# A change to a kernel

A Trainium2 kernel in raw Bass. Each change is traced through the code before it is run; then its result is given, and at the end why.

## The inputs

From the reference program:

~~~python
D_MODEL = 2048
BATCH = 1
SEQ = 256
DEPTH = 1
HEAD_DIM = 128
N_ATTN_HEADS = 8
ATTN_WIDTH = N_ATTN_HEADS * HEAD_DIM
CONV_CHANNELS = D_MODEL - ATTN_WIDTH
CONV_GROUPS = 8
MIX_WIDTH = ATTN_WIDTH + CONV_CHANNELS
IN_COLS = 3 * ATTN_WIDTH + 2 * CONV_CHANNELS
MOBA_BLOCK = 256
MOBA_TOPK = 3
Q_CHUNK = 64
CONV_WIDTH = 31
D_FF = 4 * D_MODEL
RMS_EPS = 1e-6
LN_EPS = 1e-5
DEPTH_2 = 2
GRID_W = 64
CTX_LEN = 256
HALF_DIM = HEAD_DIM // 2
AXIS_FREQS = HEAD_DIM // 4
ROPE_THETA = 10000.0
N_HEADS_A = 8
N_KV_A = 2
N_HEADS_B = 8
N_KV_B = 2
G_A = N_HEADS_A // N_KV_A
G_B = N_HEADS_B // N_KV_B
Q_BLOCK = 128
WINDOW = 128
BAND = Q_BLOCK + 2 * WINDOW
ATTN_SCALE = HEAD_DIM ** -0.5
NEG_INF = -1e30
Q_W = (N_HEADS_A + N_HEADS_B) * HEAD_DIM
KV_A_W = N_KV_A * HEAD_DIM
KV_B_W = N_KV_B * HEAD_DIM
KV_W = 2 * KV_A_W + 2 * KV_B_W
ATTN_WIDTH_2 = Q_W
EVEN_IN = Q_W + KV_W + ATTN_WIDTH_2
POOL_WIDTH = D_MODEL
POOL_SIZES = (2, 4, 8, 16)
N_POOL_GROUPS = len(POOL_SIZES)
EPS = 1e-6
def setup_inputs(seed=0):
    out = dict(first_inputs(seed))
    for name, value in second_inputs(seed + 1).items():
        if name != "x":
            out[name + "_2"] = value
    return out
def setup_inputs(seed=0):
    import zlib
    import numpy as np
    out = dict(_drawn_inputs(seed))
    spreads = {}
    factors = {'g_mix_pre': 2.945,
     'b_glu': 3.598,
     'ln_conv_g': 3.406,
     'ln_conv_b': 4.214,
     'g_mix_post': 3.649,
     'g_ffn_pre': 4.186,
     'g_ffn_post': 4.714,
     'ev_mod_b_2': 3.235,
     'ev_pre_g_2': 5.105,
     'ev_post_g_2': 22.478,
     'ev_q_norm_2': 8.0,
     'ev_k_norm_2': 8.0,
     'ev_sink_2': 8.0,
     'od_mod_b_2': 4.494,
     'od_pre_g_2': 4.745,
     'od_post_g_2': 23.053,
     'od_pool_scale_2': 3.255}
    for name, (base, spread) in spreads.items():
        noise = np.random.default_rng([zlib.crc32(name.encode()), seed]).standard_normal(out[name].shape)
        drawn = base * np.exp(spread * noise) if base else spread * noise
        out[name] = __import__('jax').numpy.asarray(drawn.astype(out[name].dtype))
    for name, factor in factors.items():
        out[name] = (out[name] * factor).astype(out[name].dtype)
    return out
~~~

## The kernel

This version passes the check below. Parts that the changes do not touch are left out, as marked.

~~~python
import math
from contextlib import ExitStack
import numpy as np
import concourse.bass as bass
import concourse.mybir as mybir
F32 = mybir.dt.float32
F32R = mybir.dt.float32r
ACT = mybir.ActivationFunctionType
ALU = mybir.AluOpType
AX = mybir.AxisListType
P = 128
T = 256
TT = T // P
D = 2048
KT = D // P
BW = 512
NBLK = D // BW
STEPS = 8
KPS = KT // STEPS
SLOTS = 4
FT = BW // P
# ... lines 22 to 24 left out
TAPS = 31
PAD = TAPS - 1
SCALE = HD ** -0.5
RMS_EPS = 1e-6
LN_EPS = 1e-5
POOL_PAD = 16
# ... lines 31 to 38 left out
BLOCK, ACC = {}, {}
_b = _a = 0
for _name, _nb, _na in PRODUCTS:
    BLOCK[_name], ACC[_name] = _b, _a
# ... lines 43 to 51 left out
MOD_VECTORS = dict(MOD_UNITS)
# ... lines 53 to 71 left out
NORM_TMP0 = {2: 0, 3: KT // 2, 4: KT // 2 + KT}
R0, R1, R2, R3, SCRATCH = 0, 4096, 8192, 10240, 11264
HPAD = T + PAD
UPAD = T + 2 * POOL_PAD
def build_program(nc, io, out):
# ... lines 77 to 81 left out
    with ExitStack() as ctx:
        def sb(name, shape, dt=F32):
            return ctx.enter_context(nc.sbuf_tensor(name, shape, dt))
        def sem(name):
            return ctx.enter_context(nc.semaphore(name))
# ... lines 87 to 90 left out
        mod_sum = sb("mod_sum", [P, 2, D])
        a_hi = sb("a_hi", [P, KT, T], F32R)
        a_lo = sb("a_lo", [P, KT, T], F32R)
        b_hi = sb("b_hi", [P, KT, T], F32R)
        b_lo = sb("b_lo", [P, KT, T], F32R)
        scratch = sb("scratch", [P, SCRATCH])
        cols = sb("cols", [P, NCOLS])
        ident = sb("ident", [P, P])
        ones = sb("ones", [P, P])
# ... lines 100 to 105 left out
        mod_cols = sb("mod_cols", [P, 8, KT])
        root_one = sb("root_one", [P, 1])
# ... lines 108 to 112 left out
        norm_s = sb("norm_s", [P, 8])
# ... lines 114 to 116 left out
        EV_GATE, EV_SHIFT, EV_SHIFT_C, EV_SCALE, EV_SCALE_C, OD_SHIFT, OD_SCALE, OD_GATE = range(8)
        acc = [ctx.enter_context(nc.psum_tensor(f"acc{i}", [P, 1024], F32)) for i in range(2)]
        aux = ctx.enter_context(nc.psum_tensor("aux", [P, 4, 512], F32))
        h_dram = nc.dram_tensor("h_spill", (T, D), F32, kind="Internal").ap()
        def view(off, *shape):
            n = math.prod(shape)
            v = scratch[:, off:off + n]
            if len(shape) == 2:
                v = v.rearrange("p (a b) -> p a b", a=shape[0])
            elif len(shape) == 3:
                v = v.rearrange("p (a b c) -> p a b c", a=shape[0], b=shape[1])
            return v
        Y = view(R0, TT, D)
# ... lines 130 to 147 left out
        conv_y = mod_sum[:, 1, :].rearrange("p (c t) -> p c t", c=CONV_TILES)
        conv_sq = view(R1, CONV_TILES, T)
        ff_sum = Y
        relu = view(R2, FT, T)
        hid = view(R2 + FT * T, FT, T)
        q_T = view(R0, 16, T)
# ... lines 154 to 161 stand in the diff
        v_stage2 = view(R2 + 1536, 4, HD)
        z_gate = view(R2 + 2048, FT, T)
        score2 = [aux[:, 0:2, :].rearrange("p a n -> p (a n)"), acc[1][:, :]]
        gated = view(R2, FT, T)
        mod_tmp = view(R2 + 2048, 4, T)
        silu_g = view(R0, KT, T)
        u_pad = view(R2, FT, UPAD)
# ... lines 169 to 182 left out
        step_done = sem("step_done")
        acc_free = sem("acc_free")
# ... lines 185 to 191 left out
        x_in = sem("x_in")
# ... lines 193 to 197 left out
        ssq_ready = sem("ssq_ready")
# ... lines 199 to 202 left out
        tr_done = sem("tr_done")
        norm_hi = sem("norm_hi")
        norm_tmp = sem("norm_tmp")
        rstd_row = sem("rstd_row")
        rstd_ready = sem("rstd_ready")
        a_ready = sem("a_ready")
# ... lines 209 to 224 left out
        exp_done = sem("exp_done")
# ... lines 226 to 246 left out
        q_tr = sem("q_tr")
        q_T_ready = sem("q_T_ready")
# ... lines 249 to 259 left out
        row_ready = sem("row_ready")
        out_done = sem("out_done")
        def span(i, n):
# ... lines 263 to 269 stand in the diff
        def _(sp):
            def load_block(b, w, row_tile, column):
                for q in range(4):
                    sp.wait_ge(split_done, 8 * b + 2 * q + 2)
                    sp.dma_start(raw[:, q], w[:, row_tile(4 * q), column]).then_inc(raw_in[q], 16)
            def rows(first=0):
                return lambda k: slice(first + k, first + k + 4)
            for tt in range(TT):
                sp.dma_start(X[:, tt, :], io["x"][tt * P:(tt + 1) * P, :]).then_inc(x_first[tt], 16)
            sp.dma_start(ident[:], io["ident"]).then_inc(const_in, 16)
# ... lines 280 to 292 left out
            for u, (column, quarter) in enumerate(OUT_UNITS):
# ... lines 294 to 299 left out
                if u == 11:
                    sp.wait_ge(conv_ready, 8)
                    sp.dma_start(X, tok(io["x"])).then_inc(x_in, 16)
# ... lines 303 to 352 left out
        def _(pool):
            nc.gpsimd.memset(ones[:], 1.0).then_inc(ones_ready, 1)
# ... lines 355 to 386 left out
            def stage_q(h, par):
                if not isinstance(h, int) or h >= 2:
                    pool.wait_ge(scores, HEAD2 + h - 1)
                nc.gpsimd.tensor_copy(q_stage2[:, par, :], q_T[:, span(h, 1), :].rearrange("p a t -> p (a t)")).then_inc(q_staged, 1)
            def head_slots(i, slots, loads=True):
                for j in slots:
                    stage_q(4 * i + j + 1, (j + 1) % 2)
                    if j == 0:
                        pool.wait_ge(pv_done, HEAD2 + 4 * i + 2)
# ... lines 396 to 402 stand in the diff
            head_slots(3, range(3), False)
            for half in range(2):
                load_half("od_scale", "od", 1, KT - 1, half)
            first_loads("od_gate", "od", 2, "od_scale")
            load_mod("od_gate", "od", 2, 1, KT)
        @block.scalar
        def _(act):
            def split_hi(b, steps):
                for s in steps:
                    act.wait_ge(step_done, 8 * b + s + 1)
                    if s % 2 == 0:
                        act.wait_ge(raw_in[s // 2], 16 * (b + 1))
                    nc.scalar.activation(w_hi[:, s % SLOTS], raw[:, s // 2, KPS * (s % 2):KPS * (s % 2) + KPS, :],
                                         ACT.Copy).then_inc(hi_ready, 1)
            def run_ahead(b):
                split_hi(b, range(4, 8))
                split_hi(b + 1, range(4))
# ... lines 420 to 422 left out
            def block_done(b):
                act.wait_ge(step_done, 4 + 8 * (b + 1))
            def sums_of_squares(src, product, tiles=range(TT)):
                for tt in tiles:
                    nc.scalar.activation(product[:, tt, :], src[:, tt, :], ACT.Square, accum_out=norm_s[:, tt:tt + 1]).then_inc(ssq_ready, 1)
            def load_root():
                nc.scalar.activation(root_one[:], ones[:, 0:1], ACT.Sqrt)
            def root(n):
                act.wait_ge(var_ready, n + 1)
                nc.scalar.activation(norm_s[:, 4:6], norm_s[:, 2:4], ACT.Sqrt).then_inc(std_ready, 1)
            def norm_scaled(m, scale, hi, pairs):
                for j in pairs:
                    act.wait_ge(tr_done, KT // 2 * m + j + 1)
                    for k in (2 * j, 2 * j + 1):
                        nc.scalar.activation(hi[:, k, :], norm_bank(m, k), ACT.Copy, scale=scale[:, k:k + 1]).then_inc(norm_hi, 1)
            def pair_modulated(m, scale, shift, hi, pairs):
                for j in pairs:
                    act.wait_ge(tr_done, KT // 2 * m + j + 1)
                    for k in (2 * j, 2 * j + 1):
                        if j % 2:
                            nc.scalar.activation(hi[:, k, :], norm_bank(m, k), ACT.Identity, bias=shift[:, k:k + 1],
                                                 scale=scale[:, k:k + 1]).then_inc(norm_hi, 1)
                        else:
                            if m > 2 or k > 3:
                                act.wait_ge(a_ready, KT * m + 2 * j - 2)
                            nc.scalar.activation(mod_tmp[:, k % 4, :], norm_bank(m, k), ACT.Identity, bias=shift[:, k:k + 1],
                                                 scale=scale[:, k:k + 1]).then_inc(norm_tmp, 1)
# ... lines 450 to 469 stand in the diff
                for tt in range(TT):
                    nc.scalar.activation(junk[:, tt, :], acc[par][:, BW * tt:BW * (tt + 1)], ACT.Square,
                                         accum_out=ssq_part[:, tt, span(i, 1)]).then_inc(y_squared, 1)
            def residual_squares(columns):
                for c in columns:
                    for tt in range(TT):
                        act.wait_ge(h_ready, TT * c + tt + 1)
                        nc.scalar.activation(Y[:, tt, BW * c:BW * (c + 1)], X[:, tt, BW * c:BW * (c + 1)], ACT.Square,
                                             accum_out=ssq_part[:, tt, c:c + 1]).then_inc(ssq_ready, 1)
# ... lines 479 to 498 left out
            for i in range(2):
# ... lines 500 to 505 left out
                for f in range(FT):
                    e = nc.scalar.activation(sig[:, f, :], acc[0][:, T * f:T * (f + 1)], ACT.Sigmoid,
                                             bias=col("b_glu", 8 + 4 * i + f))
# ... lines 509 to 541 left out
            def head_slot1(m):
# ... lines 543 to 546 left out
                if m < HEADS:
                    act.wait_ge(neg_max, m + 1)
                    for tt in range(TT):
                        e = nc.scalar.activation(prob1[:, p, tt, :], score1[p][:, T * tt:T * (tt + 1)], ACT.Exp,
                                                 bias=soft[:, p, 2 + tt:3 + tt], scale=SCALE, accum_out=soft[:, p, 4 + tt:5 + tt])
                    e.then_inc(exp_done, 1)
                    act.wait_ge(inv_ready, m + 1)
                    for tt in range(TT):
                        nc.scalar.activation(prob1[:, p, tt, :], prob1[:, p, tt, :], ACT.Copy,
                                             scale=soft[:, p, tt:tt + 1]).then_inc(prob_ready, 1)
# ... lines 557 to 577 left out
            for k in range(CONV_TILES + 1):
                if k < CONV_TILES:
                    nc.scalar.activation(conv_sq[:, k, :], conv_y[:, k, :], ACT.Silu, bias=col("ln_b", k),
                                         scale=col("ln_g", k)).then_inc(conv_sq_ready, 1)
# ... lines 582 to 657 left out
            def first_pairs(m, block, scale, shift):
                pair_modulated(m, scale, shift, a_hi, range(4))
                split_hi(block, [4])
                pair_modulated(m, scale, shift, a_hi, [4])
                split_hi(block, [5])
                pair_modulated(m, scale, shift, a_hi, [5, 6])
                split_hi(block, [6])
                pair_modulated(m, scale, shift, a_hi, [7])
                split_hi(block, [7])
            first_pairs(2, b + 1, mod_cols[:, EV_SCALE, :], mod_cols[:, EV_SHIFT, :])
# ... lines 668 to 719 stand in the diff
                nc.scalar.activation(prob_T2[:, 2 * half:2 * half + 2, :], aux[:, 2, :].rearrange("p (k t) -> p k t", t=T),
                                     ACT.Copy).then_inc(prob_T_ready, 1)
            def head_read(h):
                act.wait_ge(pv_done, HEAD2 + h + 3)
                nc.scalar.activation(q_T[:, span(h, 1), :], aux[:, 3, 0:T].rearrange("p (a t) -> p a t", a=1),
                                     ACT.Copy).then_inc(head_out, 1)
            def z_silu(i):
# ... lines 727 to 729 left out
                nc.scalar.activation(z_gate, acc[0][:, :].rearrange("p (f t) -> p f t", f=FT), ACT.Silu).then_inc(acc_free, 1)
            def z_round(i):
                act.wait_ge(z_mul, i + 1)
                nc.scalar.activation(b_hi[:, span(4 * i, FT), :], q_T[:, span(4 * i, FT), :], ACT.Copy).then_inc(z_hi, 1)
            def head_slots(i, windowed, first=False):
                for j in range(4):
                    h = 4 * i + j
                    p = j % 2
                    ahead = Z + i + (j >= 2), (2 * j + 4) % STEPS
# ... lines 739 to 744 left out
                    act.wait_ge(neg_max, HEAD2 + h + 1)
                    for tt in range(TT):
                        e = nc.scalar.activation(prob2[:, p, tt, :], score2[p][:, 512 * tt:512 * (tt + 1)], ACT.Exp,
                                                 bias=soft[:, p, 2 + tt:3 + tt], scale=SCALE,
                                                 accum_out=soft[:, p, 4 + tt:5 + tt])
                    if windowed:
# ... lines 751 to 756 stand in the diff
                        z_round(i - 1)
                    split_hi(ahead[0], [ahead[1] + 1])
            head_slots(0, False, True)
            head_slots(1, False)
# ... lines 761 to 768 left out
            def gate_row(g):
                for j in range(4):
                    act.wait_ge(row_sum, 4 * g + j + 1)
                    nc.scalar.activation(grow[:, BW * j:BW * (j + 1)], aux[:, j, :], ACT.Copy).then_inc(row_ready, 1)
# ... lines 773 to 792 left out
            def u_round(g):
                act.wait_ge(u_pooled, g + 1)
                nc.scalar.activation(b_hi[:, FT * g:FT * (g + 1), :], pooled, ACT.Copy).then_inc(u_hi, 1)
# ... lines 796 to 835 left out
        def _(dve):
# ... lines 837 to 841 left out
            def split_lo(b, steps):
                for s in steps:
                    dve.wait_ge(hi_ready, 8 * b + s + 1)
                    nc.vector.tensor_tensor(w_lo[:, s % SLOTS], raw[:, s // 2, KPS * (s % 2):KPS * (s % 2) + KPS, :],
                                            w_hi[:, s % SLOTS].bitcast(F32), ALU.subtract).then_inc(split_done, 1)
            def run_ahead(b, between=None):
                for m in range(4):
                    split_lo(b + (m >= 2), (4, 5) if m == 0 else (6, 7) if m == 1 else (0, 1) if m == 2 else (2, 3))
                    if between:
                        between(m)
# ... lines 852 to 875 left out
            def halves(unit, h0, n):
                for h in range(h0, h0 + n):
                    mod_step(unit, h // 2, h % 2)
            def three(unit, kt0):
                return lambda m: halves(unit, 2 * kt0 + (0, 2, 3, 5)[m], (2, 1, 2, 1)[m])
            def each(unit, h0, counts):
                return lambda m: halves(unit, h0 + sum(counts[:m]), counts[m])
# ... lines 883 to 907 left out
            def mean_eps(n, total, result, meanwhile=None):
                nc.vector.tensor_scalar(norm_s[:, 2:4], total, 1.0 / D, RMS_EPS, ALU.mult, ALU.add).then_inc(var_ready, 1)
                if meanwhile:
                    meanwhile()
                dve.wait_ge(std_ready, n + 1)
                link(nc.vector.reciprocal(result, norm_s[:, 4:6]))
            def token_diagonals():
                for tt in range(TT):
                    nc.vector.tensor_scalar(token_diag[:, tt, :], ident[:], norm_s[:, 6 + tt:7 + tt], None,
                                            ALU.mult).then_inc(scale_ready, 1)
            def norm_scaled(m, scale, hi, lo, pairs):
                for j in pairs:
                    dve.wait_ge(norm_hi, KT * m + 2 * j + 2)
                    for k in (2 * j, 2 * j + 1):
                        nc.vector.scalar_tensor_tensor(lo[:, k, :], norm_bank(m, k), scale[:, k:k + 1],
                                                       hi[:, k, :].bitcast(F32), ALU.mult, ALU.subtract).then_inc(a_ready, 1)
            def pair_modulated(m, scale, shift, hi, lo, pairs):
                for j in pairs:
                    tmp = mod_tmp[:, 2 * j % 4:2 * j % 4 + 2, :]
                    dve.wait_ge(norm_hi, KT * m + 2 * j + 2)
                    if j % 2:
                        if j > 1:
                            dve.wait_ge(a_ready, KT * m + 2 * j - 2)
# ... lines 931 to 935 left out
                    nc.vector.tensor_tensor(lo[:, 2 * j:2 * j + 2, :], tmp, hi[:, 2 * j:2 * j + 2, :].bitcast(F32),
                                            ALU.subtract).then_inc(a_ready, 2)
            def first_pairs(m, block, scale, shift):
                def pairs(*js):
# ... lines 940 to 946 left out
                pairs(2)
                split_lo(block, [3])
                pairs(3)
                split_lo(block, [4])
                pairs(4)
                split_lo(block, [5])
                pairs(5, 6)
# ... lines 954 to 963 stand in the diff
            dve.wait_ge(const_in, 80)
            nc.vector.tensor_scalar(neg_sink[:], col("sink", 0, HEADS), -1.0, None, ALU.mult)
            dve.wait_ge(ssq_ready, 2)
            mean_eps(0, norm_s[:, 0:2], norm_s[:, 6:8])
            token_diagonals()
            split_lo(0, (0, 1))
# ... lines 970 to 983 left out
            def conv_taps(n):
                for o in range(tap_now[0], min(tap_now[0] + n, CONV_TILES * TAPS)):
                    pair, t, c = o // (2 * TAPS), o % (2 * TAPS) // 2, o % 2
                    ct = 2 * pair + c
                    src, y, w = conv_in[:, ct, t:t + T], conv_y[:, ct, :], col("w_dw", TAPS * ct + t)
# ... lines 989 to 995 left out
            for i in range(2):
# ... lines 997 to 1006 left out
                dve.wait_ge(acc_free, 2 + ACC["u"] + 2 * i + 1)
# ... lines 1008 to 1157 left out
            def ff_mods(n):
                def turn(unit, part, sums_before, temp, p, start):
                    first, count = spread(p, start, 4, 5, 0, 4 * MOD_VECTORS[unit])
# ... lines 1161 to 1198 left out
            def ff_add(g, bi):
                block_done(BLOCK["ff"] + 8 * g + 4 + bi)
                s = ff_sum[:, :, BW * bi:BW * (bi + 1)]
                product = acc[bi % 2][:, :].rearrange("p (t n) -> p t n", t=TT)
# ... lines 1203 to 1211 left out
            def last_add(n):
                block_done(BLOCK["ff"] + 28 + n)
                for tt in range(TT):
                    part = ff_sum[:, tt, BW * n:BW * (n + 1)]
                    nc.vector.tensor_tensor(part, part, acc[n % 2][:, BW * tt:BW * (tt + 1)], ALU.add).then_inc(ff_tile, 1)
# ... lines 1217 to 1248 left out
            first_pairs(2, BLOCK["evq"], mod_cols[:, EV_SCALE, :], mod_cols[:, EV_SHIFT, :])
            dve.wait_ge(table_in, 32)
            def head_norm(m, src, gain):
                dve.wait_ge(q_sq, m + 1)
                link(nc.vector.tensor_reduce(head_s[:, 0:8], rope_t[0].rearrange("p (h d) -> p h d", h=8), AX.X, ALU.add))
                nc.vector.tensor_scalar(head_s[:, 0:8], head_s[:, 0:8], 1.0 / HD, RMS_EPS, ALU.mult, ALU.add).then_inc(head_var, 1)
                dve.wait_ge(head_std, m + 1)
# ... lines 1256 to 1265 stand in the diff
                nc.vector.tensor_tensor(t1, src, cos, ALU.mult)
# ... lines 1267 to 1298 stand in the diff
                                            ident[:].unsqueeze(1).to_broadcast([P, FT, P]),
                                            mod_cols[:, src, FT * j:FT * (j + 1)].unsqueeze(2).to_broadcast([P, FT, P]),
                                            ALU.mult).then_inc(diag_ready, 1)
            Z = BLOCK["evz"]
            def z_gating(i):
                dve.wait_ge(head_out, 2 + 4 * (i + 1))
                dve.wait_ge(acc_free, 2 + ACC["evz"] + i + 1)
                heads = q_T[:, span(4 * i, FT), :]
                nc.vector.tensor_tensor(heads, heads, z_gate, ALU.mult).then_inc(z_mul, 1)
            def z_split(i):
                dve.wait_ge(z_hi, i + 1)
                nc.vector.tensor_tensor(b_lo[:, span(4 * i, FT), :], q_T[:, span(4 * i, FT), :],
                                        b_hi[:, span(4 * i, FT), :].bitcast(F32), ALU.subtract).then_inc(z_ready, 1)
            def head_slots(i, windowed, first=False):
                for j in range(4):
                    h = 4 * i + j
                    p = j % 2
                    ahead = Z + i + (j >= 2), (2 * j + 4) % STEPS
                    s3 = score2[p].rearrange("p (t k) -> p t k", t=TT)
                    dve.wait_ge(scores, HEAD2 + h + 1)
# ... lines 1319 to 1322 left out
                    dve.wait_ge(head_max, HEAD2 + h + 1)
                    if windowed:
                        nc.vector.tensor_scalar(soft[:, p, 2:4], soft[:, p, 0:2], -SCALE, neg_sink[:, span(h - 8, 1)],
                                                ALU.mult, ALU.min).then_inc(neg_max, 1)
                    else:
# ... lines 1328 to 1333 stand in the diff
                        dve.wait_ge(sum_ready, h - 7)
                    nc.vector.reciprocal(soft[:, p, 0:2], soft[:, p, 4:6]).then_inc(inv_ready, 1)
                    dve.wait_ge(inv_ready, HEAD2 + h + 1)
# ... lines 1337 to 1356 left out
            for n in range(4):
# ... lines 1358 to 1363 left out
                if n == 1:
                    dve.wait_ge(x_in, 48)
# ... lines 1366 to 1374 left out
            dve.wait_ge(a_ready, 5 * KT)
            nc.vector.memset(u_pad, 0.0).then_inc(u_zero, 1)
            def pool_windows(g):
                size = POOL_SIZES[g]
                bufs = (win_a, win_b)
                def add(level):
                    w, out_of = 2 ** (level + 1), 8 - 2 ** level
                    lo, hi = POOL_PAD - out_of, POOL_PAD + T + out_of
                    src = bufs[(level + 1) % 2] if level else u_pad
# ... lines 1384 to 1406 left out
            for n in range(8):
                windows = pool_windows(n - 1) if 1 <= n <= 4 else None
                def beside(m):
                    if windows:
                        windows(m)
                    each("od_gate", 10 + sum(sum(c) for c in gate_steps[:n]), gate_steps[n])(m)
                    if n == 7 and m == 2:
                        mod_turn("od_gate", 0, 0, 4, raw_temp)
# ... lines 1415 to 1422 left out
            for g in range(4):
# ... lines 1424 to 1432 left out
                nc.vector.tensor_tensor(a_lo[:, FT * g:FT * (g + 1), :], gated, a_hi[:, FT * g:FT * (g + 1), :].bitcast(F32),
                                        ALU.subtract).then_inc(p_ready, 1)
# ... lines 1435 to 1446 left out
            dve.wait_ge(acc_free, 2 + ACC["odo"] + 4)
# ... lines 1448 to 1450 left out
        def _(pe):
            def step_feature(b, s, a2, hi, lo, first=None):
                first = s == 0 if first is None else first
# ... lines 1454 to 1463 left out
            def step_tokens(b, s, a2, hi, lo, slot=None):
                slot = s % SLOTS if slot is None else slot
                for t in range(KPS):
                    k = KPS * s + t
                    for tt in range(TT):
                        o = a2[:, BW * tt:BW * (tt + 1)]
                        ah = hi[:, k, P * tt:P * (tt + 1)]
                        nc.tensor.matmul(o, ah, w_hi[:, slot, t, :], start=s == 0 and t == 0, stop=False, skip_group_check=True)
                        nc.tensor.matmul(o, ah, w_lo[:, slot, t, :], start=False, stop=False, skip_group_check=True)
# ... lines 1473 to 1485 stand in the diff
                for j in groups:
# ... lines 1487 to 1493 stand in the diff
                    elif j > 3:
                        pe.wait_ge(a_ready, KT * m + 2 * j - 6)
                    for k in range(2):
                        for tt in range(TT):
                            o = norm_bank(m, 2 * j + k)[:, P * tt:P * (tt + 1)]
                            tile = src[:, tt, P * (2 * j + k):P * (2 * j + k + 1)]
                            if m == 1:
                                e = nc.tensor.transpose(o, tile, ident[:])
                            else:
                                e = nc.tensor.matmul(o, tile, token_diag[:, tt, :], start=True, stop=True)
                    e.then_inc(tr_done, 1)
            def norm_product(m, b, a, form, lead):
                transposes(m, X, range(lead))
                pe.wait_ge(acc_free, a + 1)
                for s in range(STEPS):
                    pe.wait_ge(a_ready, KT * m + KPS * s + KPS)
                    pe.wait_ge(split_done, 8 * b + s + 9)
                    form(b, s, acc[0][:, :], a_hi, a_lo).then_inc(step_done, 1)
# ... lines 1512 to 1528 left out
            pe.sem_inc(step_done, SLOTS)
# ... lines 1530 to 1535 left out
            def qkv_step(n, s):
# ... lines 1537 to 1540 left out
                form = step_feature if n % 3 < 2 else step_tokens
# ... lines 1542 to 1625 left out
            for g0, groups, unit in ((1, 1, "od_shift"), (2, 1, "ev_shift"), (3, 1, "ev_scale")):
                with pe.Fori(g0, g0 + groups) as g:
# ... lines 1628 to 1631 left out
                    with pe.Fori(0, 2) as i:
                        for par in range(2):
                            bi = 8 * g + 4 + 2 * i + par
                            product(BLOCK["ff"] + bi, ACC["ff"] + bi, par, step_tokens, b_hi, b_lo, hid_ready, FT, 4 * g)
                sum_mod(unit, 2, g0 - 1)
            pe.wait_ge(mod_cols_ready, 3)
            def q_transposes(n, tiles):
# ... lines 1639 to 1673 stand in the diff
                pe.wait_ge(prob_ready, TT * (HEAD2 + h + 1))
                if half or not isinstance(h, int) or h > 0:
                    pe.wait_ge(prob_T_ready, HEADS + 2 * h + half)
                for k in range(2):
                    for tt in range(TT):
                        e = nc.tensor.transpose(aux[:, 2, T * k + P * tt:T * k + P * (tt + 1)],
                                                prob2[:, p, tt, P * (2 * half + k):P * (2 * half + k + 1)], ident[:])
                e.then_inc(prob_tr, 1)
            def weigh_v(h, i):
# ... lines 1683 to 1685 left out
                for k in range(4):
                    e = nc.tensor.matmul(aux[:, 3, 0:T], v_stage2[:, k, :], prob_T2[:, k, :], start=k == 0, stop=k == 3)
                e.then_inc(pv_done, 1)
            def z_step(i, s):
                pe.wait_ge(split_done, 8 * (Z + i) + s + 9)
                step_feature(Z + i, s, acc[0][:, :], a_hi, a_lo).then_inc(step_done, 1)
            def head_slots(i, first=False):
# ... lines 1693 to 1698 stand in the diff
                                             k_T[:, span(i, 1), :].rearrange("p a t -> p (a t)"), start=True, stop=True)
# ... lines 1700 to 1708 stand in the diff
                    if before:
                        weigh_v(h - 1, i - 1 if j == 0 else i)
            head_slots(0, True)
# ... lines 1712 to 1716 left out
            def gate_rows(g):
                for j in range(4):
                    pe.wait_ge(diag_ready, 4 * g + j + 1)
                    nc.tensor.matmul(aux[:, j, :], ones[:], grow[:, BW * j:BW * (j + 1)], start=True, stop=True).then_inc(row_sum, 1)
            pe.wait_ge(acc_free, 2 + ACC["evo"])
# ... lines 1722 to 1736 left out
            for g in range(4):
                pe.wait_ge(acc_free, ACC["pool"] + g + 1)
                pe.wait_ge(u_ready, g + 1)
                for x in range(2):
                    s = 2 * g + x
                    pe.wait_ge(split_done, 8 * b + s + 9)
                    step_feature(b, s, acc[g % 2][:, :], b_hi, b_lo, first=x == 0).then_inc(step_done, 1)
            pe.wait_ge(a_ready, 5 * KT)
# ... lines 1745 to 1750 left out
def shape_constants():
# ... lines 1752 to 1764 left out
    tiles = lambda a: a.reshape(TT, P, -1).transpose(1, 0, 2).reshape(P, -1)
# ... lines 1766 to 1807 left out
~~~

## The check

Each version is built for the chip and then run in the instruction-level simulator with its race detector on. The run must end, and the outputs must be finite and agree with the reference within bounds. A version can fail by a data race, a semaphore race, a deadlock, NaN or inf, wrong values, a read of memory that it has not written, or a refusal by the build. The simulator fills memory that was never written with NaN and refuses most reads of bytes that still belong to an earlier tile.

## Change 1, to the kernel above

~~~diff
--- before.py
+++ after.py
@@ -154,8 +154,13 @@
         k_T = view(R1, 4, 512)
         v_tok2 = view(R1 + 2048, 4, 512)
         q_sb = [view(R2 + 1024 * i, 1024) for i in range(2)]
+        kB_sb = view(R2 + 2048, 1024)
         ctx_junk = mod_sum[:, 1, :].bitcast(mybir.dt.bfloat16).rearrange("p (t n) -> p t n", t=TT)
         rope_t = [mod_sum[:, 1, 1024 * i:1024 * (i + 1)] for i in range(2)]
+        rope_t_late = [mod_sum[:, 1, 1024 + 512 * i:1024 + 512 * (i + 1)] for i in range(2)]
+        aux_high = aux[:, 2:4, :].rearrange("p a n -> p (a n)")
+        kv_acc = [(acc[0][:, :], aux_high), (acc[1][:, :], acc[0][:, :])]
+        CTX_PAIRS = ((0, 1, 2, 3), (4, 5, 6, 7))
         prob2 = mod_sum[:, 1, :].rearrange("p (b t k) -> p b t k", b=2, t=TT)
         prob_T2 = view(R2, 4, T)
         q_stage2 = view(R2 + 1024, 2, T)
@@ -263,7 +268,7 @@
             return slice(i, i + n) if isinstance(i, int) else bass.ds(i, n)
         def norm_bank(m, k):
             j = k // 2
-            return aux[:, 2 + j % 2 if m == 3 and j > 3 else j % 4, T * (k % 2):T * (k % 2) + T]
+            return aux[:, 2 + j % 2 if m == 3 else j % 4, T * (k % 2):T * (k % 2) + T]
         block = ctx.enter_context(nc.Block())
         HEAD1, HEAD2 = 0, HEADS
         @block.sync
@@ -396,7 +401,7 @@
                         nc.gpsimd.tensor_copy(v_stage2, v_tok2[:, :, span(i * HD, HD)]).then_inc(v_staged, 1)
                     if loads:
                         load_half("od_scale", "od", 1, KT // 2 + 1 + 2 * i + j // 2, j % 2)
-            pool.wait_ge(q_T_ready, 6)
+            pool.wait_ge(q_T_ready, 5)
             stage_q(0, 0)
             with pool.Fori(0, 3) as i:
                 head_slots(i, range(4))
@@ -450,20 +455,14 @@
                     if j % 2 == 0:
                         act.wait_ge(norm_tmp, NORM_TMP0[m] + j + 2)
                         nc.scalar.activation(hi[:, 2 * j:2 * j + 2, :], mod_tmp[:, 2 * j % 4:2 * j % 4 + 2, :], ACT.Copy).then_inc(norm_hi, 2)
-            def norm_modulated(m, scale, shift, hi, tiles=range(KT)):
-                def rounded(k):
-                    act.wait_ge(norm_tmp, NORM_TMP0[m] + k + 1)
-                    nc.scalar.activation(hi[:, k, :], mod_tmp[:, k % 4, :], ACT.Copy).then_inc(norm_hi, 1)
-                for k in tiles:
-                    if k % 2 == 0:
-                        act.wait_ge(tr_done, KT // 2 * m + k // 2 + 1)
-                    if m > 2 or k > 3:
-                        act.wait_ge(a_ready, KT * m + k - 3)
-                    nc.scalar.activation(mod_tmp[:, k % 4, :], norm_bank(m, k), ACT.Identity, bias=shift[:, k:k + 1],
-                                         scale=scale[:, k:k + 1]).then_inc(norm_tmp, 1)
-                    if k > tiles[0]:
-                        rounded(k - 1)
-                rounded(tiles[-1])
+            def ctx_pair(j):
+                act.wait_ge(tr_done, KT // 2 * 3 + j + 1)
+                act.wait_ge(a_ready, KT * 3 + (2 * j - 2 if j > 1 else 0))
+                for k in (2 * j, 2 * j + 1):
+                    nc.scalar.activation(mod_tmp[:, k % 4, :], norm_bank(3, k), ACT.Identity, bias=mod_cols[:, EV_SHIFT_C, k:k + 1],
+                                         scale=mod_cols[:, EV_SCALE_C, k:k + 1]).then_inc(norm_tmp, 1)
+                act.wait_ge(norm_tmp, NORM_TMP0[3] + 2 * j + 2)
+                nc.scalar.activation(b_hi[:, 2 * j:2 * j + 2, :], mod_tmp[:, 2 * j % 4:2 * j % 4 + 2, :], ACT.Copy).then_inc(norm_hi, 2)
             def row_block(name, i, par):
                 block_done(BLOCK[name] + i)
                 act.wait_ge(acc_free, 2 + ACC[name] + i)
@@ -668,52 +667,70 @@
             def q_block(b, par, n):
                 block_done(b)
                 nc.scalar.activation(q_sb[n % 2], acc[par][:, :], ACT.Copy).then_inc(acc_free, 1)
-            def head_norm(n, src, m):
+            def head_squares(src, m):
                 act.wait_ge(acc_free, 2 + ACC["evq"] + (m + 1 if m < 2 else 6))
                 if m:
                     act.wait_ge(q_roped, 1 if m == 1 else 4)
                 nc.scalar.activation(rope_t[0], src, ACT.Square).then_inc(q_sq, 1)
+            def head_root(m):
                 act.wait_ge(head_var, m + 1)
                 nc.scalar.activation(head_s[:, 8:16], head_s[:, 0:8], ACT.Sqrt).then_inc(head_std, 1)
             def q_out(n):
                 act.wait_ge(q_tr, n + 1)
+                src = acc[1][:, :].rearrange("p (a n) -> p a n", a=2) if n == 5 else aux[:, 0:2, :]
                 dst = (q_T[:, FT * n:FT * (n + 1), :] if n < 4 else k_T[:, 2 * (n - 4):2 * (n - 4) + 2, :])
-                nc.scalar.activation(dst, aux[:, 0:2, :] if n >= 4 else
-                                     aux[:, 0:2, :].rearrange("p a (h t) -> p (a h) t", t=T), ACT.Copy).then_inc(q_T_ready, 1)
-            ctx_tiles = [range(4), range(4, 8), range(8, KT), ()]
-            for n in range(4):
+                nc.scalar.activation(dst, src if n >= 4 else src.rearrange("p a (h t) -> p (a h) t", t=T),
+                                     ACT.Copy).then_inc(q_T_ready, 1)
+            b = BLOCK["evq"]
+            for tt in range(TT):
+                act.wait_ge(x_in, 32)
+                sums_of_squares(Y, ctx_junk, [tt])
+            split_hi(b + 1, range(2))
+            root(5)
+            split_hi(b + 1, range(2, 4))
+            for n in range(3):
                 b = BLOCK["evq"] + n
-                if n == 0:
-                    for tt in range(TT):
-                        act.wait_ge(x_in, 32)
-                        sums_of_squares(Y, ctx_junk, [tt])
-                    split_hi(b + 1, range(2))
-                    root(5)
-                    split_hi(b + 1, range(2, 4))
-                else:
-                    run_ahead(b)
+                pairs = CTX_PAIRS[n] if n < 2 else ()
                 q_block(b, n % 2, n)
-                if ctx_tiles[n]:
-                    norm_modulated(3, mod_cols[:, EV_SCALE_C, :], mod_cols[:, EV_SHIFT_C, :], b_hi, ctx_tiles[n])
                 if n < 2:
-                    head_norm(n, q_sb[n % 2], n)
-                if n >= 1:
+                    head_squares(q_sb[n % 2], n)
+                split_hi(b + 1, [4])
+                if n < 2:
+                    head_root(n)
+                if n:
                     q_out(n - 1)
+                split_hi(b + 1, [5])
+                if n < 2:
+                    ctx_pair(pairs[0])
+                split_hi(b + 1, (6, 7))
+                if n < 2:
+                    ctx_pair(pairs[1])
+                split_hi(b + 2, (0, 1))
+                if n < 2:
+                    ctx_pair(pairs[2])
+                split_hi(b + 2, [2])
+                if n < 2:
+                    ctx_pair(pairs[3])
+                split_hi(b + 2, [3])
+            q_block(BLOCK["evq"] + 3, 1, 3)
+            q_out(2)
             for m in range(2):
-                n = 4 + m
                 b = BLOCK["evkv"] + m
-                run_ahead(b)
+                split_hi(b, range(4, 8))
+                q_out(3 + m)
+                if m == 1:
+                    nc.scalar.activation(root_one[:], ones[:, 0:1], ACT.Exp)
+                split_hi(b + 1, range(4))
                 block_done(b)
-                kv = q_sb[n % 2].rearrange("p (t n) -> p t n", t=4)
-                for side in range(2):
-                    a4 = acc[side][:, :].rearrange("p (t n) -> p t n", t=TT)
+                kv = (kB_sb if m else q_sb[0]).rearrange("p (t n) -> p t n", t=4)
+                for side in (range(2) if m == 0 else (1, 0)):
+                    a4 = kv_acc[m][side].rearrange("p (t n) -> p t n", t=TT)
                     nc.scalar.activation(kv[:, 2 * side:2 * side + 2, :], a4[:, :, 0:256], ACT.Copy)
                     nc.scalar.activation(v_tok2[:, 2 * side:2 * side + 2, 256 * m:256 * (m + 1)], a4[:, :, 256:512],
                                          ACT.Copy).then_inc(acc_free, 1)
                 if m == 0:
-                    head_norm(n, q_sb[n % 2], 2)
-                q_out(n - 1)
-            q_out(5)
+                    head_squares(q_sb[0], 2)
+                    head_root(2)
             Z = BLOCK["evz"]
             def prob_copy(h, half):
                 act.wait_ge(prob_tr, HEADS + 2 * h + half + 1)
@@ -751,6 +768,8 @@
                         e = nc.scalar.activation(soft[:, p, 6:8], soft[:, p, 2:4], ACT.Exp, bias=col("sink", h - 8))
                     e.then_inc(exp_done, 1)
                     split_hi(ahead[0], [ahead[1]])
+                    if first and j == 2:
+                        q_out(5)
                     if not first or j >= 1:
                         prob_copy(h - 1, 1)
                     if j == 2 and not first:
@@ -954,10 +973,10 @@
                 split_lo(block, [6])
                 pairs(7)
                 split_lo(block, [7])
-            def norm_modulated(m, hi, lo, tiles=range(KT)):
-                for k in tiles:
-                    dve.wait_ge(norm_hi, KT * m + k + 1)
-                    nc.vector.tensor_tensor(lo[:, k, :], mod_tmp[:, k % 4, :], hi[:, k, :].bitcast(F32), ALU.subtract).then_inc(a_ready, 1)
+            def ctx_low(j):
+                dve.wait_ge(norm_hi, KT * 3 + 2 * j + 2)
+                nc.vector.tensor_tensor(b_lo[:, 2 * j:2 * j + 2, :], mod_tmp[:, 2 * j % 4:2 * j % 4 + 2, :],
+                                        b_hi[:, 2 * j:2 * j + 2, :].bitcast(F32), ALU.subtract).then_inc(a_ready, 2)
             dve.sem_inc(split_done, 8)
             dve.sem_inc(acc_free, 2)
             dve.sem_inc(head_out, 2)
@@ -1256,10 +1275,10 @@
                 link(nc.vector.reciprocal(head_s[:, 8:16], head_s[:, 8:16]))
                 link(nc.vector.tensor_tensor(src, src, head_s[:, 8:16].unsqueeze(2).to_broadcast([P, 8, HD]), ALU.mult))
                 link(nc.vector.tensor_tensor(src, src, qk_gain[:, gain, :].unsqueeze(1).to_broadcast([P, 8, HD]), ALU.mult))
-            def rope(src, heads):
+            def rope(src, heads, temps=rope_t):
                 n = TT * heads * HD
-                t1 = rope_t[0][:, 0:n].rearrange("p (t h d) -> p t h d", t=TT, h=heads)
-                t2 = rope_t[1][:, 0:n].rearrange("p (t h d) -> p t h d", t=TT, h=heads)
+                t1 = temps[0][:, 0:n].rearrange("p (t h d) -> p t h d", t=TT, h=heads)
+                t2 = temps[1][:, 0:n].rearrange("p (t h d) -> p t h d", t=TT, h=heads)
                 half = HD // 2
                 cos = rope_cos.unsqueeze(2).to_broadcast([P, TT, heads, HD])
                 sin = rope_sin.unsqueeze(2).to_broadcast([P, TT, heads, HD])
@@ -1267,32 +1286,39 @@
                 nc.vector.tensor_tensor(t2[:, :, :, 0:half], src[:, :, :, half:HD], sin[:, :, :, 0:half], ALU.mult)
                 link(nc.vector.tensor_tensor(t2[:, :, :, half:HD], src[:, :, :, 0:half], sin[:, :, :, half:HD], ALU.mult))
                 nc.vector.tensor_tensor(src, t1, t2, ALU.add).then_inc(q_roped, 1)
-            def ctx_rms(m):
-                if m == 2:
-                    dve.wait_ge(ssq_ready, 12)
-                    mean_eps(5, norm_s[:, 0:2], norm_s[:, 6:8])
-                    token_diagonals()
-            ctx_tiles = [range(4), range(4, 8), range(8, KT), ()]
-            for n in range(4):
-                if n == 0:
-                    split_lo(BLOCK["evq"] + 1, (0, 1))
-                    ctx_rms(2)
-                    split_lo(BLOCK["evq"] + 1, (2, 3))
-                else:
-                    run_ahead(BLOCK["evq"] + n, each("od_scale", 0, (1, 1, 1, 1)) if n == 3 else None)
-                norm_modulated(3, b_hi, b_lo, ctx_tiles[n])
+            b = BLOCK["evq"]
+            split_lo(b + 1, (0, 1))
+            dve.wait_ge(ssq_ready, 12)
+            mean_eps(5, norm_s[:, 0:2], norm_s[:, 6:8])
+            token_diagonals()
+            split_lo(b + 1, (2, 3))
+            for n in range(3):
+                b = BLOCK["evq"] + n
+                pairs = CTX_PAIRS[n] if n < 2 else ()
                 dve.wait_ge(acc_free, 2 + ACC["evq"] + n + 1)
                 if n < 2:
                     head_norm(n, q_sb[n % 2].rearrange("p (h d) -> p h d", h=8), 0)
+                    split_lo(b + 1, [4])
                 rope(q_sb[n % 2].rearrange("p (t h d) -> p t h d", t=TT, h=FT), FT)
-            for m in range(2):
-                n = 4 + m
-                run_ahead(BLOCK["evkv"] + m, each("od_scale", 4 + 6 * m, (1, 2, 1, 2)))
-                dve.wait_ge(acc_free, 2 + ACC["evkv"] + 2 * (m + 1))
-                k3 = q_sb[n % 2]
-                if m == 0:
-                    head_norm(2, k3.rearrange("p (h d) -> p h d", h=8), 1)
-                rope(k3[:, 0:512].rearrange("p (t h d) -> p t h d", t=TT, h=2), 2)
+                if n == 2:
+                    split_lo(b + 1, [4])
+                for i, (ahead, steps) in enumerate(((b + 1, [5]), (b + 1, [6, 7]), (b + 2, [0, 1]), (b + 2, [2]))):
+                    split_lo(ahead, steps)
+                    if n < 2:
+                        ctx_low(pairs[i])
+                    else:
+                        halves("od_scale", i, 1)
+                split_lo(b + 2, [3])
+            dve.wait_ge(acc_free, 2 + ACC["evq"] + 4)
+            rope(q_sb[1].rearrange("p (t h d) -> p t h d", t=TT, h=FT), FT)
+            run_ahead(BLOCK["evkv"], each("od_scale", 4, (1, 2, 1, 2)))
+            dve.wait_ge(acc_free, 2 + ACC["evkv"] + 2)
+            head_norm(2, q_sb[0].rearrange("p (h d) -> p h d", h=8), 1)
+            rope(q_sb[0][:, 0:512].rearrange("p (t h d) -> p t h d", t=TT, h=2), 2)
+            run_ahead(BLOCK["evkv"] + 1, each("od_scale", 10, (1, 2, 1, 2)))
+            def late_rope():
+                dve.wait_ge(acc_free, 2 + ACC["evkv"] + 4)
+                rope(kB_sb[:, 0:512].rearrange("p (t h d) -> p t h d", t=TT, h=2), 2, rope_t_late)
             def gate_diagonals(src):
                 for j in range(4):
                     nc.vector.tensor_tensor(grow[:, BW * j:BW * (j + 1)].rearrange("p (f n) -> p f n", f=FT),
@@ -1328,6 +1354,8 @@
                         nc.vector.tensor_scalar(soft[:, p, 2:4], soft[:, p, 0:2], -SCALE, None, ALU.mult).then_inc(neg_max, 1)
                     if j == 1 and not first:
                         z_gating(i - 1)
+                    if first and j == 0:
+                        late_rope()
                     dve.wait_ge(exp_done, HEAD2 + h + 1)
                     if windowed:
                         nc.vector.tensor_tensor(soft[:, p, 4:6], soft[:, p, 4:6], soft[:, p, 6:8], ALU.add).then_inc(sum_ready, 1)
@@ -1473,13 +1501,15 @@
                         last = nc.tensor.matmul(o, lo[:, k, P * tt:P * (tt + 1)], w_hi[:, slot, t, :], skip_group_check=True,
                                                 start=False, stop=s == STEPS - 1 and t == KPS - 1)
                 return last
-            def product(b, a, par, form, hi, lo, ready=None, per=1, base=0):
+            def product(b, a, par, form, hi, lo, ready=None, per=1, base=0, beside=None):
                 pe.wait_ge(acc_free, a + 1)
                 for s in range(STEPS):
                     if ready is not None:
                         pe.wait_ge(ready, base + (KPS * s + KPS - 1) // per + 1)
                     pe.wait_ge(split_done, 8 * b + s + 9)
                     form(b, s, acc[par][:, :], hi, lo).then_inc(step_done, 1)
+                    if beside:
+                        beside(s)
             def transposes(m, src, groups=range(KT // 2)):
                 if m != 1:
                     pe.wait_ge(scale_ready, TT * (m + 1))
@@ -1487,7 +1517,7 @@
                     if m in (1, 2, 4):
                         pe.wait_ge(h_ready, TT * NBLK * {1: 0, 2: 1, 4: 2}[m] + TT * (j // 2 + 1))
                     if m == 3:
-                        if j > 3:
+                        if j > 1:
                             pe.wait_ge(norm_tmp, NORM_TMP0[3] + 2 * j - 2)
                         else:
                             pe.wait_ge(a_ready, 3 * KT)
@@ -1639,35 +1669,36 @@
                 pe.wait_ge(q_roped, n + 1)
                 if n:
                     pe.wait_ge(q_T_ready, n)
-                else:
-                    pe.wait_ge(norm_tmp, NORM_TMP0[3] + 4)
-                src = q_sb[n % 2]
+                src = q_sb[n % 2] if n < 5 else kB_sb
                 for x, (dst, s) in enumerate(tiles):
-                    e = nc.tensor.transpose(aux[:, dst // 4, P * (dst % 4):P * (dst % 4 + 1)], src[:, P * s:P * (s + 1)], ident[:])
+                    o = acc[1][:, P * dst:P * (dst + 1)] if n == 5 else aux[:, dst // 4, P * (dst % 4):P * (dst % 4 + 1)]
+                    e = nc.tensor.transpose(o, src[:, P * s:P * (s + 1)], ident[:])
                 e.then_inc(q_tr, 1)
             q_tiles = [(TT * h + tt, FT * tt + h) for h in range(FT) for tt in range(TT)]
             k_tiles = [(4 * h + tt, 2 * tt + h) for h in range(2) for tt in range(4)]
             for n in range(4):
+                def ctx_beside(s):
+                    if n < 3 and s in (1, 3, 5, 6):
+                        transposes(3, Y, [CTX_PAIRS[n - 1][(s + 1) // 2 - 1 if s < 6 else 3]])
                 if n:
-                    product(BLOCK["evq"] + n, ACC["evq"] + n, n % 2, step_tokens, a_hi, a_lo)
+                    product(BLOCK["evq"] + n, ACC["evq"] + n, n % 2, step_tokens, a_hi, a_lo, beside=ctx_beside)
+                    q_transposes(n - 1, q_tiles)
                 else:
                     norm_product(2, BLOCK["evq"], ACC["evq"], step_tokens, 4)
-                if n < 3:
-                    transposes(3, Y, (range(2), range(2, 4), range(4, 8))[n])
-                if n:
-                    q_transposes(n - 1, q_tiles)
+            pe.wait_ge(a_ready, 4 * KT)
             for m in range(2):
                 b = BLOCK["evkv"] + m
-                pe.wait_ge(acc_free, ACC["evkv"] + 2 * m + 2)
-                pe.wait_ge(a_ready, 4 * KT)
+                x_acc, ctx_acc = kv_acc[m]
+                pe.wait_ge(acc_free, ACC["evkv"] + 1 + m)
                 for s in range(STEPS):
                     pe.wait_ge(split_done, 8 * b + s + 9)
-                    step_tokens(b, s, acc[0][:, :], a_hi, a_lo)
-                    step_tokens(b, s, acc[1][:, :], b_hi, b_lo).then_inc(step_done, 1)
-                q_transposes(3 + m, q_tiles if m == 0 else k_tiles)
-            q_transposes(5, k_tiles)
-            pe.wait_ge(q_T_ready, 6)
-            pe.wait_ge(acc_free, 2 + ACC["evz"])
+                    step_tokens(b, s, x_acc, a_hi, a_lo)
+                    if m == 1 and s == 0:
+                        pe.wait_ge(acc_free, 2 + ACC["evkv"] + 1)
+                    step_tokens(b, s, ctx_acc, b_hi, b_lo).then_inc(step_done, 1)
+                    if s == 3:
+                        q_transposes(3 + m, q_tiles if m == 0 else k_tiles)
+            pe.wait_ge(q_T_ready, 5)
             Z = BLOCK["evz"]
             def prob_transposes(h, j, half):
                 p = j % 2
@@ -1693,6 +1724,9 @@
                 for j in range(4):
                     h = 4 * i + j
                     before = not first or j >= 1
+                    if first and j in (1, 3):
+                        pe.wait_ge(acc_free, 2 + ACC["evz"])
+                        pe.wait_ge(q_T_ready, 6 if j == 3 else 5)
                     pe.wait_ge(q_staged, h + 1)
                     for tt in range(TT):
                         e = nc.tensor.matmul(score2[j % 2][:, 512 * tt:512 * (tt + 1)], q_stage2[:, j % 2, P * tt:P * (tt + 1)],
@@ -1700,9 +1734,12 @@
                     e.then_inc(scores, 1)
                     if before:
                         prob_transposes(h - 1, j + 1, 0)
-                    if j == 0 and not first:
-                        pe.wait_ge(acc_free, 2 + ACC["evz"] + i)
+                    if j == 0:
+                        pe.wait_ge(acc_free, 1 + ACC["evz"] if first else 2 + ACC["evz"] + i)
                     z_step(i, 2 * j)
+                    if first and j == 2:
+                        pe.wait_ge(exp_done, HEAD2 + 2)
+                        q_transposes(5, k_tiles)
                     if before:
                         prob_transposes(h - 1, j + 1, 1)
                     z_step(i, 2 * j + 1)
~~~

### Trace

1. The diff, hunk by hunk.
 - Views: `kB_sb` (scratch 10240..11264), `rope_t_late` (`mod_sum[:,1,1024:2048]`), `aux_high` (aux banks 2,3), `kv_acc`, `CTX_PAIRS`.
 - `norm_bank`: m=3 always uses aux banks 2,3.
 - Pool: `q_T_ready` wait goes from 6 to 5.
 - ACT: `ctx_pair` replaces `norm_modulated`; `head_norm` is split; `q_out(5)` reads `acc[1]`; the evq/evkv schedule is rewritten, with evkv sides (1,0) for m=1; `q_out(5)` moves to the first head_slots, j=2.
 - DVE: `ctx_low`, `temps` in `rope`, new schedule, `late_rope` in slot j=0.
 - PE: `beside` in `product`, transposes(3) inside blocks evq+1 and evq+2, m=3 waits from j>1, evkv accumulators, `q_transposes(5)` into `acc[1]`, new waits in head_slots.

2. Context pairs on PE. `s in (1, 3, 5, 6)` maps to indices 0,1,2,3. At n=1 pairs 0..3 run, at n=2 pairs 4..7, at n=3 none. Waits: j=0,1 use `a_ready` 48, so every m=2 bank read is over. j=2 waits `norm_tmp` 8+2=10, which is pair 0 read from bank 2. j=3 waits 12 (pair 1, bank 3), and j=7 waits 20, which is pairs 0..5 read, including pair 5 in bank 3. The banks close.

3. Does `q_T` overwrite `Y` too soon? Both start at scratch 0. `q_out(0)` writes 0..1024, which is `Y[:,0,0:1024]`, the columns of pairs 0..3. It waits `q_tr` 1, issued by PE after those pairs; the Trainium skill's TensorE page states that MATMULs complete in program order. `q_out(1)` writes 1024..2048 after `q_tr` 2, when pairs 4..7 are done. Closed.

4. `mod_tmp` reuse. `ctx_pair(j)` waits `a_ready` 48+2j-2. `ctx_low(j-2)` raises it to 48+2(j-2)+2, the same number. Pair 2 waits 50 and pair 7 waits 60. `norm_tmp` gains 16, reaching 24 = `NORM_TMP0[4]`. `norm_hi` and `a_ready` reach 64. All match.

5. Deadlock in n=0. ACT: `q_block`, squares, hi of step 4 (PE step 0), root, hi of 5 (PE step 1), pair 0 (transposed after step 1), hi of 6,7 (PE steps 2,3, whose splits were made before the loop), pair 1 (after step 3), next block's 0,1 (PE steps 4,5), pair 2 (after step 5), step 2 (PE 6), pair 3 (after step 6), step 3 (PE 7). DVE gives lo of 4 after `head_norm`, which needs only squares and root; then rope, 5, low 0, 6/7, low 1, 0/1, low 2, 2, low 3, 3. PE step 5 needs lo 5, which precedes `ctx_low(0)`; pair 2's `a_ready` 50 comes from `ctx_low(0)`. No cycle. n=1 is the same, with `q_out(0)` waiting for a transpose that PE makes before step 0 of the next block completes.

6. n=2 and evq+3. DVE ropes `q_sb[0]` (`q_roped` 3), then splits and runs od_scale halves 0..3; halves 4..9 and 10..15 follow, the same sequence as before. The temporaries of `mod_step` and the Pool loads are in lines left out, so their overlap cannot be tested. `q_block(…,1,3)` rewrites `q_sb[1]` after `q_out(1)` waited `q_tr` 2.

7. evkv, m=0. PE waits `acc_free` ACC+1, which is three evq frees, so `acc[0]` (evq+2) is read. Banks 2,3 are free by `a_ready` 64. After step 3 `q_transposes(3)` writes banks 0,1, with `q_T_ready` 3 and `q_roped` 4, both independent of later steps. ACT needs steps 0..3 for its four splits, then waits `q_tr` 4. No cycle.

8. evkv, m=1. `acc[1]` needs ACC+2, the evq+3 free. `acc[0]` needs `2 + ACC["evkv"] + 1`, the side-0 free of m=0. `q_transposes(4)` after step 3 needs `q_roped` 5, from head_norm(2), whose square waits for `acc_free` 2+evq+6 and `q_roped` 4, both met. `kB_sb` aliases `mod_tmp`: its last reader is `ctx_low(7)`, ordered through PE's `a_ready` 64 and `block_done`. Closed.

9. Does score h=0 or z step 0 start on live PSUM? h=0 writes aux 0,1 after `q_T_ready` 5 (`q_out(4)` read them). z uses `acc[0]` after `1 + ACC["evz"]`, three evkv frees. Side order `(1, 0)` makes the third free `kv_acc[1][1]` = `acc[0]`. h=1 uses `acc[1]` after all four. Closed; the order of sides matters and is right. Bank 2, for prob transposes, was freed in m=0.

10. Pool at `q_T_ready` 5. `q_stage2` and `v_stage2` lie in `q_sb[1]` (9216..10240), last read by `q_transposes(3)`. k of evkv+1 now lives in `kB_sb`, outside it. The v columns for i=0,1 were copied by ACT before `q_out(4)`, and ACT is strict FIFO. v for i=2 is staged after `pv_done`, which follows ACT copies made later than evkv+1. `prob_T2` lies in `q_sb[0]`, read by `q_transposes(4)` before `q_tr` 5.

11. `late_rope`. It waits all four frees, then works in `mod_sum[:,1,1024:2048]`. `prob2` with p=0 is 0..1024, so exp of h=0 does not touch it. p=1 is written by exp of h=1 after `neg_max` of h=1, which DVE issues after the rope's add on a FIFO queue. n=2·2·128=512 fits each half. `q_roped` becomes 6.

12. `q_transposes(5)`. PE at j=2 waits `exp_done` HEAD2+2: exps of h=0,1 are done, and DVE's maximum of `acc[1]` precedes the exp of h=1. It writes 8 tiles over `acc[1]`. ACT at j=2 splits Z+1 step 0 (needs z step 4, issued before these transposes), then `q_out(5)` waits `q_tr` 6. PE needs nothing ACT issues after that. h=3 waits `q_T_ready` 6 before rewriting `acc[1]`. `k_T[:,2:4]` is first used at i=2.

13. Could `z_gate`, the same bytes as `kB_sb`, be written early? `z_silu(0)` needs z block 0 finished, and steps 5..7 follow `q_transposes(5)` on PE. Closed. `root_one` with Exp only writes a dummy column. The removed `norm_modulated` has no printed caller left; m=4 has pair forms.

14. Nothing printed fails. The riskiest new access is `q_transposes(5)` writing `acc[1]` among the scores, closed by `pe.wait_ge(exp_done, HEAD2 + 2)` and the later `q_T_ready` 6 wait. The remaining uncertainty is in unseen lines for `mod_step` and Pool loads. The forecast is a pass.

Verdict before the run: it passes the check (chance of passing: 86 in 100).

### Result

The version passed the check. It also gave the right result on a Trainium2 chip.

## Why change 1 passed

A near version failed with a data race:

~~~text
RaceCondition: Single-core race (core 0)
WRITE(scratch) without proper synchronization with prior op READ(scratch) which is PE instruction #7159, but this WRITE is only synchronized with PE instructions through #7146.
Prior Instruction I-13302 :  PE Matmult wait:S[norm_tmp]>=12 out=[dt.float32@aux_set+1536:[[2048, 128], [1, 128]]] in=[dt.float32@ln_rstd_set:[[256, 128], [1, 128]], dt.float32@scratch_set+768:[[11264, 128], [1, 128]]] start_tensor_calc=True stop_tensor_calc=True tile_size=(128, 128) tile_position=(0, 0) 
[cut]
~~~

From that version to this one (the hunks that bear on the fault; 4 others are left out):

~~~diff
--- before.py
+++ after.py
@@ -161,5 +161,5 @@
         aux_high = aux[:, 2:4, :].rearrange("p a n -> p (a n)")
         kv_acc = [(acc[0][:, :], aux_high), (acc[1][:, :], acc[0][:, :])]
-        CTX_PAIRS = ((0, 1, 2), (3, 4, 5), (6, 7), ())
+        CTX_PAIRS = ((0, 1, 2, 3), (4, 5, 6, 7))
         prob2 = mod_sum[:, 1, :].rearrange("p (b t k) -> p b t k", b=2, t=TT)
         prob_T2 = view(R2, 4, T)
@@ -1686,6 +1679,6 @@
             for n in range(4):
                 def ctx_beside(s):
-                    if s in (1, 3, 5) and s // 2 < len(CTX_PAIRS[n - 1]):
-                        transposes(3, Y, [CTX_PAIRS[n - 1][s // 2]])
+                    if n < 3 and s in (1, 3, 5, 6):
+                        transposes(3, Y, [CTX_PAIRS[n - 1][(s + 1) // 2 - 1 if s < 6 else 3]])
                 if n:
                     product(BLOCK["evq"] + n, ACC["evq"] + n, n % 2, step_tokens, a_hi, a_lo, beside=ctx_beside)
~~~

`Y` and `q_T` both begin at scratch 0. Pair `j` of the context reads 256 columns of each token tile, so pairs 0 to 3 cover scratch 0 to 1024 of tile 0. `q_out(0)` writes exactly that range, and `q_out(1)` writes 1024 to 2048, pairs 4 to 7. Here `CTX_PAIRS = ((0, 1, 2, 3), (4, 5, 6, 7))`, with `s in (1, 3, 5, 6)`, makes PE read four pairs inside each of the products of n = 1 and n = 2, before `q_transposes(n - 1, q_tiles)`. `act.wait_ge(q_tr, n + 1)` therefore covers every reader.

The near version had `((0, 1, 2), (3, 4, 5), (6, 7), ())`, so pair 3 was read in the product after `q_transposes(0)`. The message fits: `norm_tmp` >= 12 is 8+4, pair 3, and `scratch_set+768` is its first tile. The writer is not named; it is likely `q_out(0)`. In the version that passed, that copy follows a split that waits for step 0 of the next block; the near version's order on ACT is not printed. Step 1 has 12 matmuls, and pair 3's first matmul comes next, 13 after step 0's last: #7146 to #7159.

The rule, that a write must be ordered after all earlier reads of its bytes, comes from the message. That the last increment covers earlier matmuls comes from the Trainium skill's TensorE page, which has them complete in program order.

The trace in hindsight. Step 3 decided it: it matched `q_out(0)` with pairs 0 to 3 and `q_out(1)` with pairs 4 to 7, the overlap that raced in the near version. Step 14 ranked `q_transposes(5)` as the riskiest access instead; no printed run tests its wait.

Recounted and right: `norm_tmp` 10, 12 and 20, `a_ready` 50 and 60, and the third evkv free being `acc[0]`. The pass settles, for the simulator, the doubt of steps 6 and 14 about left-out `mod_step` and Pool lines. Step 12 also leans on DVE's maximum, whose lines are left out. The separate chip run gave the right result.

To carry over. When reads of a buffer are spread over later products while another view of it is filled piece by piece, match each piece's byte range with the last read of those bytes, and check that this read is issued on the same engine before the matmul or transpose whose increment the writer waits for.
